# A change to a kernel

A Trainium2 kernel in raw Bass. Each change is traced through the code before it is run; then its result is given, and at the end why.

## The inputs

From the reference program:

~~~python
D_MODEL = 1024
BATCH = 1
SEQ = 1024
DEPTH = 1
GLA_HEADS = 4
GLA_KEY_DIM = D_MODEL // 2
GLA_VALUE_DIM = D_MODEL
GLA_HEAD_K = GLA_KEY_DIM // GLA_HEADS
GLA_HEAD_V = GLA_VALUE_DIM // GLA_HEADS
GATE_RANK = 16
GATE_NORMALIZER = 16.0
CHUNK = 64
POOL_GROUPS = 4
POOL_WIDTH = D_MODEL // 2
POOL_GROUP_W = POOL_WIDTH // POOL_GROUPS
POOL_OUT_GROUP_W = D_MODEL // POOL_GROUPS
POOL_WINDOWS = (2, 4, 8, 16)
N_BRANCHES = 2
D_FF = -(-8 * D_MODEL // (3 * 256)) * 256
IN_WIDTH = 2 * GLA_KEY_DIM + 2 * GLA_VALUE_DIM + 2 * GATE_RANK + POOL_WIDTH + N_BRANCHES * D_MODEL
EPS = 1e-6
ML_HEADS = 4
ML_QK = 64
ML_V = 128
ML_CONV = 4
ML_CHUNK = 64
MLA_HEADS = 8
MLA_NOPE = 64
MLA_ROPE = 32
MLA_V = 64
MLA_Q_RANK = 256
MLA_KV_RANK = 128
ROPE_THETA = 10000.0
Q_BLOCK = 128
D_FF_2 = 4 * D_MODEL
ML_WIDTH = ML_HEADS * ML_V
MLA_WIDTH = MLA_HEADS * MLA_V
MIX_WIDTH = ML_WIDTH + MLA_WIDTH
QK_COLS = 2 * ML_HEADS * ML_QK
GATE_COLS = 2 * ML_HEADS
_drawn_inputs = setup_inputs
def setup_inputs(seed=0):
    out = dict(first_inputs(seed))
    for name, value in second_inputs(seed + 1).items():
        if name != "x":
            out[name + "_2"] = value
    return out
def setup_inputs(seed=0):
    import zlib
    import numpy as np
    out = dict(_drawn_inputs(seed))
    spreads = {}
    factors = {'b_decay_fwd': 3.6,
     'b_decay_bwd': 3.493,
     'conv_b_2': 23.009,
     'q_norm_2': 6.955,
     'kv_norm_2': 4.3,
     'ml_head_norm_2': 8.0}
    for name, (base, spread) in spreads.items():
        noise = np.random.default_rng([zlib.crc32(name.encode()), seed]).standard_normal(out[name].shape)
        drawn = base * np.exp(spread * noise) if base else spread * noise
        out[name] = jnp.asarray(drawn.astype(out[name].dtype))
    for name, factor in factors.items():
        out[name] = (out[name] * factor).astype(out[name].dtype)
    return out
~~~

## The kernel

This version passes the check below. Parts that the changes do not touch are left out, as marked.

~~~python
import itertools
from contextlib import ExitStack
import concourse.bass as bass
from concourse import mybir
ALU = mybir.AluOpType
ACT = mybir.ActivationFunctionType
AX = mybir.AxisListType
F32 = mybir.dt.float32
F32R = mybir.dt.float32r
I32 = mybir.dt.int32
BF16 = mybir.dt.bfloat16
P = 128
D = 1024
T = 1024
# ... lines 15 to 40 left out
U_QKV = U_IN2 + N_IN2
U_WO2 = U_QKV + 16
U_END = U_WO2 + 2 + 2 * (KT - 2)
# ... lines 44 to 48 left out
for _i, (_name, _n) in enumerate(NORMS):
# ... lines 50 to 60 left out
IN_AT = {pr: m for m, pr in enumerate(IN_SEQ)}
# ... lines 62 to 67 left out
IN_POST = {pw: n + 1 for n, pw in enumerate((p, what) for p, r in IN_SEQ for what in in_posts(p, r))}
IN_SUM = {pw: n + 1 for n, pw in enumerate((p, w) for p in range(N_INP) for w in (1, 3, 2, 4))}
# ... lines 70 to 74 left out
for _u in range(U_END):
    if _u != U_IN and not (U_QKV <= _u < U_WO2 and (_u - U_QKV) % 4 >= 2):
# ... lines 77 to 100 left out
AT = {pr: m for m, pr in enumerate(SEQ)}
# ... lines 102 to 105 left out
POST_AT = {pw: n for n, pw in enumerate(POSTS)}
# ... lines 107 to 115 left out
    for first, versions, at, free in ((0, (1, 2, 3), [order.index(r) for r in range(7)], 7),
                                      (P2, (4, 5, 6, 7), [5, 1, 2, 0, 4, 3, 6], 7)):
# ... lines 118 to 155 left out
SEMS = ("in_sum in_hi in_lo in_product in_first in_post t_fresh t_gained "
        "p_norm pt_out w_hi w_split unit_done sq_done sq_added norm_sum norm_mean rstd_ready hi_ready lo_ready "
# ... lines 158 to 165 left out
        "vh_t s_ready pt_ready pv_ready gates_loaded norm_row mv_loaded "
# ... lines 167 to 171 left out
LATER = {"sw_sum": ("z_log", 24), "sw_hi": ("e_ready", 32), "sw_lo": ("state_step", 56),
# ... lines 173 to 189 left out
         "pt_high_out": ("z_ready", 2 * GH),
# ... lines 191 to 203 left out
def two_block_kernel(nc, A, out):
# ... lines 205 to 231 left out
    with ctx:
        def sb(name, shape, dt=F32, c=ctx):
            return c.enter_context(nc.sbuf_tensor(name, shape, dt))
        S = {n: ctx.enter_context(nc.semaphore(n)) for n in SEMS}
# ... lines 236 to 253 left out
        PS = [ctx.enter_context(nc.psum_tensor(f"ps{i}", [P, T], F32)) for i in range(4)]
# ... lines 255 to 311 left out
        def at(name, shape, kb, dt=F32):
            return nc.alloc_sbuf_tensor_at(name, shape, dt, offset=LEFT + int(kb * KB))
        LEFT = 16512
        R0 = 75.5
# ... lines 316 to 329 left out
        wsums_ = {q: [at(f"sw_sum{q}_{i}", [P, 4 * P], kb) for i, kb in enumerate(kbs)] for q, kbs in sums_at.items()}
        first_, u2a, u2b, u3_ = [at(f"s_{n}", [P, HALF], kb) for n, kb in
# ... lines 332 to 335 left out
        sqa, sqb_, ssqA, ssqB = [at(n, [P, T], R0 + kb) for n, kb in
# ... lines 337 to 354 left out
        def load_unit(sp, u, src, nk=KT, parts=None):
            if u.c >= 2:
                sp.wait_ge(S["w_split"], u.times(1, -1))
# ... lines 358 to 363 left out
        def load_head(sp, h, i, parts):
            u, nk, s = head_unit(h, i)
            if h != 1:
                sp.wait_ge(S["w_split"], u.times(1, -3 if h else -1))
# ... lines 368 to 370 left out
        def split_head(pool, h, i):
# ... lines 372 to 382 left out
            pool.tensor_tensor(lo, r, hi.bitcast(F32), ALU.subtract).then_inc(S["w_split"], 1)
# ... lines 384 to 386 left out
        def split_unit(pool, u, nk=KT, pieces=1):
# ... lines 388 to 398 left out
            ins.then_inc(S["w_split"], 1)
# ... lines 400 to 403 left out
        def split_lo(pool, u):
            pool.wait_ge(S["w_hi"], u.times(1, 1))
            pool.tensor_tensor(wlo[:, u.par, :], raw[:, u.par, :], whi[:, u.par, :].bitcast(F32), ALU.subtract)\
                .then_inc(S["w_split"], 1)
        def mm_unit(pe, u, xhi, xlo, nk=KT, wait_k=None, pair=None, to=None, ks=None, w=None, begin=True, end=True,
                    halves=(0, 1), back=-1):
            pe.wait_ge(S["w_split"], u.times(1, 1))
            if pair is not None:
                pe.wait_ge(S["unit_out"][(u.c - 1) % 2], nth(u.c - 1))
            elif u.c >= 2:
                pe.wait_ge(S["unit_out"][u.par], u.nth(back))
            out = PS[u.par if pair is None else pair] if to is None else to
            ks = ks or tuple(range(nk))
            hi, lo = w or (whi[:, u.par, :], wlo[:, u.par, :])
            for k in ks:
# ... lines 419 to 421 left out
                for n, (w, x) in enumerate(((w_h, xhi), (w_h, xlo), (w_l, xhi))):
# ... lines 423 to 434 left out
        def norm_add(dve, name, k, src=None):
            m = SQ_BASE[name] + k
            sq = stage[:, m % 2, :] if src is None else src
# ... lines 438 to 446 left out
        def sum_tokens(pe, pair, tiles):
            for c in range(C):
                for k, src in enumerate(tiles):
# ... lines 450 to 489 left out
        def no_wait(eng, k):
# ... lines 491 to 494 left out
        def store_dve(dve, u, first, before, pair=None):
# ... lines 496 to 499 left out
            dve.tensor_tensor(stage[:, u.par, :], PS[u.par if pair is None else pair][:, :], rstd[:, :],
# ... lines 501 to 509 left out
        def all_stored(eng, counts):
            for i in range(2):
                eng.wait_ge(S["stored"][i], counts[i])
# ... lines 513 to 607 left out
        squares = [at(f"x_squares{i}", [P, T], R0 + kb)[:, :] for i, kb in enumerate((0, 4, 8, 12, 56, 60))]
# ... lines 609 to 669 left out
        def lr_half(pe, b):
            pe.wait_ge(S["lr_landed"], 18)
            pe.wait_ge(S["xt_ev"], C)
            for k in range(KT):
                operand_half(pe, k, b)
                for n, x in enumerate((h1hi, h1lo)):
# ... lines 676 to 698 left out
        def in_ring(t, m):
            if m == N_IN_SEQ - 1:
                return w_end[t is wlo][:, :]
# ... lines 702 to 723 left out
        def in_single_lo(dve, i):
            u = Step(U_IN + 1 + i)
            dve.wait_ge(S["w_hi"], u.c + 1)
            dve.tensor_tensor(wlo[:, u.par, :], raw[:, i, :], whi[:, u.par, :].bitcast(F32), ALU.subtract)\
               .then_inc(S["w_split"], 2 - i)
        def single_tile(pe, i, k, halves):
            u = Step(U_IN + 1 + i)
            wh, wl = [t[:, u.par, k * P:(k + 1) * P] for t in (whi, wlo)]
            for n, (w, x) in enumerate(((wh, h1hi), (wh, h1lo), (wl, h1hi))):
# ... lines 733 to 736 left out
        def single_half(pe, b):
            pe.wait_ge(S["w_split"], U_IN + 2)
# ... lines 739 to 745 left out
        def single_second(pe):
            pe.wait_ge(S["w_split"], U_IN + 3)
# ... lines 748 to 768 left out
        def in_pair_load(sp, p):
            if p < 2:
                sp.wait_ge(S["w_split"], U_IN + 2 + p)
            else:
                sp.wait_ge(S["in_lo"], IN_AT[p - 2, 6] + 1)
            for i, c in enumerate(IN_PAIRS[p]):
# ... lines 775 to 803 left out
        def in_sum(pool, p, which):
# ... lines 805 to 812 left out
            elif which == 2:
# ... lines 814 to 817 left out
            elif which == 3:
# ... lines 819 to 839 left out
        def in_lo(eng, m):
            eng.wait_ge(S["in_hi"], m + 1)
            eng.tensor_tensor(in_ring(wlo, m), in_block(*IN_SEQ[m]), in_ring(whi, m).bitcast(F32), ALU.subtract)\
# ... lines 843 to 850 left out
        def in_product(pe, m):
# ... lines 852 to 875 left out
            for k in range(4):
                wh, wl = in_ring(whi, m)[:, k * P:(k + 1) * P], in_ring(wlo, m)[:, k * P:(k + 1) * P]
                for i, (w, x) in enumerate(((wh, hi), (wh, lo), (wl, hi))):
# ... lines 879 to 962 left out
        def in_post(dve, p, what):
            r = {"u2": 1, "u3": 2, "22": 3, "11": 4, "21": 5, "12": 6}.get(what)
            if r is None:
# ... lines 966 to 968 left out
            else:
# ... lines 970 to 975 left out
                elif what == "11":
# ... lines 977 to 1122 left out
        def gla_pe(pe):
# ... lines 1124 to 1168 left out
            def keys_values(h, d):
                pe.wait_ge(S["kdtok_ready"], 2 * h + d + 1)
                pe.wait_ge(S["vtok_ready"], 2 * h + 2)
                for i, c in enumerate(order(d)[:C - 1]):
# ... lines 1173 to 1177 left out
            def output(h):
# ... lines 1179 to 1181 left out
                for e in range(2):
                    for c in range(C):
# ... lines 1184 to 1189 left out
                        for i, (w, x) in enumerate(terms):
# ... lines 1191 to 1201 left out
            def mid_unit(h, i, amid=None):
# ... lines 1203 to 1206 left out
                elif i == 0 and h:
                    pe.wait_ge(S["o_rstd"], h)
                elif i != 2 or h:
# ... lines 1210 to 1244 left out
        def gla_act(act):
# ... lines 1246 to 1261 left out
            def values(h, half):
                act.wait_ge(S["vt_ready"], 2 * h + half + 1)
                if h:
                    act.wait_ge(S["o_ready"], 2 * h)
                act.activation(vtok[:, 4 * half:4 * half + 4, :],
                               PS[2 + half][:, :].rearrange("p (c e) -> p c e", c=4), ACT.Copy)\
                   .then_inc(S["vtok_ready"], 1)
            for h in range(GH):
                for d in range(2):
# ... lines 1271 to 1276 left out
                    for i, (ready, src, scale) in enumerate(
# ... lines 1278 to 1287 left out
                    if d == 0:
                        values(h, 0)
                        if h == 0:
                            values(h, 1)
# ... lines 1292 to 1304 left out
                    if h and d == 0:
                        values(h, 1)
# ... lines 1307 to 1498 left out
        def merge_dve(dve):
# ... lines 1500 to 1506 left out
            def pool(g):
# ... lines 1508 to 1525 left out
                for n, (t, count) in enumerate(edges):
# ... lines 1527 to 1553 left out
        def wo_sp(sp):
# ... lines 1555 to 1564 left out
            for k in range(4, KT):
                if k == 6:
                    sp.wait_ge(S["w_split"], U_WO + KT)
# ... lines 1568 to 1593 left out
        def x1_spilled(eng, k):
            eng.wait_ge(S["x1_spilled"][k % 2], 16 * (k // 2 + 1))
        def wo_act(act):
            for k in range(KT):
# ... lines 1598 to 1614 left out
                elif k < KT - 1:
# ... lines 1616 to 1704 left out
        def f1_sp(sp):
            for p in range(P2):
# ... lines 1707 to 1721 left out
                if p == P1O + 1:
                    sp.wait_ge(*count("hid_stored", 0, 32 * ((N_HID1 + 1) // 2)))
                    for n, k in enumerate((1, 3)):
# ... lines 1725 to 1866 left out
        def f1_dve(dve):
# ... lines 1868 to 1895 left out
            for which, what in enumerate(OUTS_OF_PAIR[2:]):
# ... lines 1897 to 1907 left out
        def f1_in_dve(dve, p):
# ... lines 1909 to 1926 left out
            for n, what in enumerate(OUTS_OF_PAIR[2:]):
# ... lines 1928 to 1936 left out
        def fin_ready(eng, n):
            eng.wait_ge(*count("s_post", posted(P1_LAST - 3 + n // 2, "21" if n == 6 else "12")))
# ... lines 1939 to 1983 left out
        def in2_weights_pool(pool, i):
            u = Step(U_IN2 + i)
            if i == 0:
# ... lines 1987 to 1990 left out
                pool.tensor_tensor(wlo_in2[:, :], raw_in2[:, :], whi_in2[:, :].bitcast(F32), ALU.subtract)\
                    .then_inc(S["w_split"], 1)
            else:
                split_lo(pool, u)
        def in2_weights_act(act):
            act.wait_ge(S["w_split"], U_IN2 + 1)
# ... lines 1997 to 2044 left out
        def in2_sp(sp):
            for j, t in enumerate(IN2_ORDER):
# ... lines 2047 to 2088 left out
        def in2_pe(pe):
            pe.wait_ge(*count("s_post", posted(P1_LAST - 1, "12")))
            for j in range(N_IN2):
# ... lines 2092 to 2097 left out
                if j == 8:
                    pe.wait_ge(S["g_step"], 2)
                    pe.wait_ge(S["rstd_ready"], NORM_AT["mix2"] + 1)
                    for w, row in enumerate((arow, mrow)):
# ... lines 2102 to 2199 left out
        def angles(dve, part):
# ... lines 2201 to 2213 left out
            for i, part in enumerate(TWO_PI):
# ... lines 2215 to 2220 left out
            dve.tensor_scalar(CSQ, CSQ, -PI, None, ALU.max).then_inc(S["ang_step"], 1)
        def lat_means(dve):
            for i, n in enumerate((2, 1)):
                dve.wait_ge(S["lat_sum"], i + 1)
                dve.tensor_scalar(tok(i), by_tile(PS[3 - i][:, :])[:, :, 0:1], 1.0 / (n * P), EPS,
                                  ALU.mult, ALU.add).then_inc(S["lat_mean"], 1)
                dve.wait_ge(S["lat_mean"], 3 * i + 1)
                dve.reciprocal(tok(i), tok(i)).then_inc(S["lat_mean"], 1)
                dve.wait_ge(S["lat_mean"], 3 * i + 2)
                diagonal(dve, lat_r[:, i, :], i).then_inc(S["lat_mean"], 1)
        def rope_key(dve):
            dve.wait_ge(S["rope_sin"], 1)
            dve.tensor_scalar(CS, CS, ptab[RP, 2:3], None, ALU.mult).then_inc(S["ang_step"], 1)
            dve.wait_ge(S["ang_step"], 11)
            dve.wait_ge(S["lat_loaded"], 32)
            dve.tensor_tensor(KROPE, acc[RO, 2, :], acc[RO, 0, :], ALU.mult).then_inc(S["ang_step"], 1)
            dve.tensor_tensor(acc[RO, 1, :], acc[SW, 2, :], acc[SW, 0, :], ALU.mult).then_inc(S["ang_step"], 1)
            dve.wait_ge(S["ang_step"], 13)
            dve.tensor_tensor(KROPE, KROPE, acc[RO, 1, :], ALU.add).then_inc(S["ang_step"], 1)
        def gates_sp(sp):
            sp.wait_ge(S["x_spilled"], 32)
            sp.wait_ge(S["stored"][U_IN2 % 2], stored2(0))
            sp.dma_start(CSQ.bitcast(I32), A["positions_2"].to_broadcast([64, T])).then_inc(S["mla_loaded"], 16)
            sp.dma_start(ptab, A["rope_table"]).then_inc(S["mla_loaded"], 16)
            sp.dma_start(ig, proj2[12 * P:12 * P + 4, :]).then_inc(S["gates_loaded"], 16)
            sp.dma_start(fz, proj2[12 * P + 4:12 * P + 8, :]).then_inc(S["gates_loaded"], 16)
            sp.dma_start(small[0:4, 60:61], A["b_gates_2"][:, 0:4].rearrange("a h -> h a"))\
              .then_inc(S["gates_loaded"], 16)
            sp.dma_start(small[0:4, 61:62], A["b_gates_2"][:, 4:8].rearrange("a h -> h a"))\
              .then_inc(S["gates_loaded"], 16)
        def rows_sp(sp):
            sp.wait_ge(S["g_step"], 4)
            sp.dma_start(r_d[0:4, :], rrow[0]).then_inc(S["r_stored"][0], 16)
            sp.dma_start(r_d[4:8, P:T], rrow[1][:, P:T]).then_inc(S["r_stored"][1], 16)
        def gates_act(act):
            act.wait_ge(S["gates_loaded"], 64)
            bf = small[0:4, 61:62]
            act.activation(lf, fz, ACT.Abs, bias=bf).then_inc(S["f_log"], 1)
            act.wait_ge(S["f_log"], 1)
            act.activation(lf, lf, ACT.Exp, scale=-1.0).then_inc(S["f_log"], 1)
            act.wait_ge(S["f_log"], 2)
            act.activation(lf, lf, ACT.Ln, bias=1.0).then_inc(S["f_log"], 1)
        def gates_dve(dve):
            dve.wait_ge(S["gates_loaded"], 64)
            bi, bf = small[0:4, 60:61], small[0:4, 61:62]
            dve.memset(on4, 1.0).then_inc(S["m_step"], 1)
            dve.wait_ge(S["m_step"], 1)
            dve.memset(by_tile(on4)[:, :, 0:1], 0.0).then_inc(S["m_step"], 1)
            dve.tensor_scalar(ig, ig, bi, None, ALU.add).then_inc(S["m_step"], 1)
            dve.wait_ge(S["f_log"], 1)
            dve.tensor_scalar(fz, fz, bf, 0.0, ALU.add, ALU.min).then_inc(S["m_step"], 1)
            dve.wait_ge(S["f_log"], 3)
            dve.wait_ge(S["m_step"], 4)
            dve.tensor_tensor(lf, fz, lf, ALU.subtract).then_inc(S["m_step"], 1)
            dve.wait_ge(S["m_step"], 5)
            dve.tensor_tensor_scan(mrow, lf, ig, 0.0, ALU.add, ALU.max).then_inc(S["m_step"], 1)
        def rows_dve(dve):
            dve.wait_ge(S["m_step"], 6)
            dve.tensor_tensor_scan(grow, on4, lf, 0.0, ALU.mult, ALU.add).then_inc(S["g_step"], 1)
            dve.wait_ge(S["g_step"], 1)
            dve.tensor_tensor(arow, ig, grow, ALU.subtract).then_inc(S["g_step"], 1)
            dve.tensor_tensor(rrow[0], grow, mrow, ALU.subtract).then_inc(S["g_step"], 1)
            dve.wait_ge(S["g_step"], 3)
            dve.tensor_tensor(by_tile(rrow[1])[:, 1:C, :], by_tile(rrow[0])[:, 1:C, :],
                              by_tile(mrow)[:, 0:C - 1, P - 1:P].to_broadcast([4, C - 1, P]), ALU.add)\
               .then_inc(S["g_step"], 1)
        def conv_dve(dve, t):
            dve.wait_ge(S["ml_consts"], 1)
            dve.wait_ge(*count("conv_loaded", 16))
            dve.wait_ge(S["am_t"], 1)
            for i in range(2):
                dve.wait_ge(S["r_stored"][i], 16)
            dve.tensor_scalar(cq[:, t, :], cb[:, t, 3:3 + T], col("conv_w_2", 12 + t), col("conv_b_2", t),
                              ALU.mult, ALU.add).then_inc(S["conv_step"], 1)
            for k in range(3):
                dve.wait_ge(S["conv_step"], 4 * t + k + 1)
                dve.scalar_tensor_tensor(out=cq[:, t, :], in0=cb[:, t, k:k + T],
                                         scalar=col("conv_w_2", 4 * k + t), in1=cq[:, t, :],
                                         op0=ALU.mult, op1=ALU.add).then_inc(S["conv_step"], 1)
        ROT, VTH = x4[:, 0, :], x4[:, 3, :]
# ... lines 2301 to 2307 stand in the diff
            for h in range(8):
                q0 = h * 96
                load_head(sp, h, 0, [
                    (0, 96, w_uq[:, :, q0:q0 + 96]), (96, 112, w_uq[:, :, q0 + 80:q0 + 96]),
                    (112, 128, w_uq[:, :, q0 + 64:q0 + 80])])
                load_head(sp, h, 1, [(0, P, w_ukv[:, :, h * P:(h + 1) * P])])
                if h == 2:
                    sp.wait_ge(S["unit_done"], U_QKV)
                    sp.wait_ge(S["ang_step"], 14)
                    sp.dma_start(kT[RO, :, :], KROPE.rearrange("p (o t) -> p o t", o=1).to_broadcast([32, 8, T]))\
                      .then_inc(S["kr_copied"], 16)
        def mla_pool(pool):
            for h in range(8):
                for i in range(2):
                    split_head(pool, h, i)
            pool.wait_ge(S["pv_ready"], 16)
        def turned_values(h):
            return PS[3][:, h % 2 * HALF:h % 2 * HALF + HALF]
        def vt_act(act, h):
            act.wait_ge(S["vh_t"], h + 1)
            act.activation(Vt[:, :, h, :], turned_values(h).rearrange("p (c e) -> p c e", c=C), ACT.Copy)\
               .then_inc(S["vh_tok"], 1)
        def mla_act(act):
            act.wait_ge(S["unit_done"], U_QKV)
            act.wait_ge(S["cs_moved"], 1)
            for h in range(8):
                uq, uk = Step(U_QKV + 2 * h), Step(U_QKV + 2 * h + 1)
                if h == 3:
                    act.wait_ge(S["mq_stored"], 64)
                act.wait_ge(S["unit_done"], uq.times(1, 1))
                act.activation(qT[NOPE, h, :], q_bank(h)[NOPE, :], ACT.Copy).then_inc(S["q_copied"], 1)
                if h == 7:
                    act.activation(small[:, 52:53], ones[:, 0:1], ACT.Exp)
                act.wait_ge(S["unit_done"], uk.times(1, 1))
                act.activation(kT[NOPE, h, :], PS[uk.par][NOPE, :], ACT.Copy)
                if h:
                    act.wait_ge(S["vh_t"], h)
                act.activation(VTH[RP, :], PS[uk.par][RP, :], ACT.Copy).then_inc(S["unit_out"][uk.par], 1)
                if h:
                    vt_act(act, h - 1)
            vt_act(act, 7)
            for n, (h, i) in enumerate(NQ):
                N = (i + 1) * P
                act.wait_ge(S["s_stat"], n + 1)
                act.activation(x4[:, n % 4, 0:N], x4[:, n % 4, 0:N], ACT.Exp, bias=sm(n, 0), scale=-1.0,
                               accum_out=e_sum(n)).then_inc(S["p_ready"], 1)
                if n:
                    low_copy(act, n - 1)
                if n in WEIGH:
                    mixa(act, WEIGH[n])
                if n in (36, 40, 44, 48):
                    logs_act(act, (n - 36) // 4)
                if n in (56, 58):
                    query_weights_act(act, (n - 56) // 2)
            low_copy(act, 63)
        def sm(n, what):
            c = 40 + 3 * (n % 4) + what
            return small[:, c:c + 1]
        def e_sum(n):
            c = 8 * (n // 8 % 2) + 4 * (n % 2) + n % 8 // 2
            return sm(n, 1) if n >= LAST8 else esum[:, c:c + 1]
        def cuts(n):
            N = (NQ[n][1] + 1) * P
            if N > HALF:
                return slice(0, HALF), slice(HALF, N)
# ... lines 2373 to 2378 stand in the diff
        def low_copy(act, n):
            s = cuts(n)[0]
# ... lines 2381 to 2397 stand in the diff
        e_row = at("inverse_sums", [P, P], R0 + 62)[0:8, :]
        e_rows = at("inverse_sums_by_row", [P, HALF], R0 + 30)[:, :]
        e_turned_at = PS[2][0:8, T - P:T]
        LAST8 = 56
        WEIGH = {8 * q + (14 if q % 2 else 13): q for q in range(7)}
        def mixa(act, q):
            k, t, bank = half_of(q)
            if q < 7:
                act.wait_ge(*count("o_weighed", q + 1))
            else:
                act.wait_ge(S["pv_ready"], 8 * (q + 1))
            act.activation(m2hi[:, k, t], bank, ACT.Copy).then_inc(S["mixa_hi"], 1)
        def mixa_low(dve, q):
            k, t, bank = half_of(q)
            dve.wait_ge(*count("mixa_hi", q + 1))
            dve.tensor_tensor(m2lo[:, k, t], bank, m2hi[:, k, t].bitcast(F32), ALU.subtract)\
               .then_inc(S["mixa_lo"], 1)
        def mla_dve(dve):
            dve.wait_ge(S["unit_done"], U_QKV)
            dve.wait_ge(S["ang_step"], 11)
            dve.tensor_copy(ROT[RP, :], CS).then_inc(S["cs_moved"], 1)
            dve.wait_ge(S["cs_moved"], 1)
            for h in range(8):
                uq = Step(U_QKV + 2 * h)
                q = q_bank(h)
                dve.wait_ge(S["unit_done"], uq.times(1, 1))
                if h:
                    dve.wait_ge(S["q_rope"], h)
                if h == 7:
                    dve.wait_ge(S["kr_copied"], 16)
                dve.tensor_tensor(qT[RO, h, :], q[RO, :], ROT[RO, :], ALU.mult).then_inc(S["q_a"], 1)
                dve.wait_ge(*count("q_copied", h + 1))
                dve.tensor_tensor(x4[RO, 1, :], q[SW, :], ROT[SW, :], ALU.mult).then_inc(S["unit_out"][uq.par], 1)
                dve.wait_ge(S["unit_out"][uq.par], uq.nth())
                dve.wait_ge(*count("q_a", h + 1))
                dve.tensor_tensor(qT[RO, h, :], qT[RO, h, :], x4[RO, 1, :], ALU.add).then_inc(S["q_rope"], 1)
            def normalise(n):
                N = (NQ[n][1] + 1) * P
                dve.wait_ge(S["p_ready"], n + 1)
                dve.reciprocal(sm(n, 2), sm(n, 1)).then_inc(S["rs_inv"], 1)
                dve.wait_ge(S["rs_inv"], n + 1 - LAST8)
                dve.tensor_scalar(x4[:, n % 4, 0:N], x4[:, n % 4, 0:N], sm(n, 2), None, ALU.mult)\
                   .then_inc(S["p_norm"], 1)
            def inverses(q):
                dve.wait_ge(*count("e_turned", q + 1))
                if q:
                    dve.wait_ge(*count("e_stored", 16 * q))
                dve.reciprocal(e_row, e_turned_at).then_inc(S["e_inverse"], 1)
            def weigh(q):
                bank = half_of(q)[2]
                dve.wait_ge(S["pv_ready"], 8 * (q + 1))
                dve.wait_ge(*count("e_landed", 32 * (q + 1)))
                dve.tensor_tensor(bank, bank, e_rows, ALU.mult).then_inc(S["o_weighed"], 1)
            dve.wait_ge(S["ml_consts"], 3)
            dve.wait_ge(S["q_rope"], 8)
            for n, (h, i) in enumerate(NQ):
                N = (i + 1) * P
                dve.wait_ge(S["s_ready"], n + 1)
                if n == 3:
                    dve.wait_ge(S["vh_t"], 8)
                if n >= 4:
                    dve.wait_ge(S["pt_ready"], PIECES[n - 4])
                dve.tensor_tensor_reduce(x4[:, n % 4, 0:N], PS[n % 2][:, 0:N], mask_row[:, T - N:T], -QK_SCALE, BIG,
                                         ALU.add, ALU.min, sm(n, 0)).then_inc(S["s_stat"], 1)
                if n >= 2:
                    high_copy(dve, n - 2)
                if n > LAST8:
                    normalise(n - 1)
                if n % 8 == 3 and n > 3:
                    inverses(n // 8 - 1)
                if n in WEIGH:
                    weigh(WEIGH[n])
                if n - 2 in WEIGH:
                    mixa_low(dve, WEIGH[n - 2])
            high_copy(dve, 62)
            normalise(63)
            high_copy(dve, 63)
        def mla_pe(pe):
            def turn_values(h):
                uk = Step(U_QKV + 2 * h + 1)
                pe.wait_ge(S["unit_out"][uk.par], uk.nth())
                if h > 1:
                    pe.wait_ge(S["vh_tok"], h - 1)
                if h == 0:
                    pe.wait_ge(S["lat_rstd"], 2)
                for c in range(C):
                    tr = pe.transpose(turned_values(h)[:, c * 64:(c + 1) * 64], VTH[RP, c * P:(c + 1) * P],
                                      ident[RP, RP])
                tr.then_inc(S["vh_t"], 1)
            pe.wait_ge(*count("latent_lo", 3))
            for h in range(8):
                if h == 1:
                    pe.wait_ge(S["lat_rstd"], 2)
                mm_unit(pe, Step(U_QKV + 2 * h), m2hi, m2lo, 2, to=q_bank(h), back=-2 if h else -1,
                        w=head_weights(h, 0))
                if h:
                    turn_values(h - 1)
                mm_unit(pe, Step(U_QKV + 2 * h + 1), m2hi[:, 2:3, :], m2lo[:, 2:3, :], 1, w=head_weights(h, 1))
            def scores(n):
                h, i = NQ[n]
                N = (i + 1) * P
                if i == 0:
                    pe.wait_ge(S["q_rope"], h + 1)
                if n >= 2:
                    pe.wait_ge(S["s_stat"], n - 1)
                for b in range(0, N, HALF):
                    w = min(HALF, N - b)
                    mm = pe.matmul(PS[n % 2][:, b:b + w], qT[0:96, h, i * P:(i + 1) * P],
                                   kT[0:96, h, b:b + w], start=True, stop=True)
                mm.then_inc(S["s_ready"], 1)
            def turn(n):
                if n >= LAST8:
                    pe.wait_ge(S["p_norm"], n + 1 - LAST8)
                else:
                    pe.wait_ge(S["p_ready"], n + 1)
                blocks = range(NQ[n][1] + 1)
                for low in (True, False):
                    if cuts(n)[not low] is None:
                        continue
                    if n:
                        if low:
                            pe.wait_ge(S["pt_out"], LOW_OUT[n - 1])
                        else:
                            pe.wait_ge(*count("pt_high_out", HIGH_OUT[n - 1]))
                            if n >= 10:
                                pe.wait_ge(*count("e_inverse", (n - 2) // 8))
                            if n % 8 == 1 and n > 1:
                                turn_sums(n // 8 - 1)
                    for j in [j for j in blocks if place(n) or (j < 4) == low]:
                        tr = pe.transpose(PS[2][:, place(n) + j * P:place(n) + (j + 1) * P],
                                          x4[:, n % 4, j * P:(j + 1) * P], ident[:, :])
                    tr.then_inc(S["pt_ready"], 1)
            def turn_sums(q):
                c = 8 * (q % 2)
                pe.transpose(e_turned_at, esum[:, c:c + 8], ident[:, :]).then_inc(S["e_turned"], 1)
            def values(m):
                a, i = m // C, m % C
                if m == 0:
                    pe.wait_ge(S["vh_tok"], 8)
                if a and i in (0, 4):
                    pe.wait_ge(S["mixa_lo"], 2 * a - (1, 0)[i // 4])
                pe.wait_ge(S["pt_out"], LOW_OUT[2 * m + 1])
                pe.wait_ge(*count("pt_high_out", HIGH_OUT[2 * m + 1]))
                for j in range(i + 1):
# ... lines 2542 to 2548 stand in the diff
            pe.wait_ge(S["kr_copied"], 16)
            scores(0)
            turn_values(7)
            pe.wait_ge(S["unit_out"][par(U_QKV + 1)], Step(U_QKV + 15).nth())
            scores(1)
            pe.wait_ge(S["unit_out"][par(U_QKV)], Step(U_QKV + 14).nth())
            for n in range(64):
                if n + 2 < 64:
                    scores(n + 2)
# ... lines 2558 to 2564 stand in the diff
            values(31)
        E1 = P + 1
        NU = C - 1
        q2, k2 = [stage[:, 0, :], ssq[:, :]], [stage[:, 1, :], rstd[:, :]]
        logs = [at(f"log_weights{h}", [P, T], R0 + kb)[:, :] for h, kb in enumerate((8, 40, 12, 44))]
        qw_rows, qw = [acc[:, 4, :], acc[:, 5, :]], [acc[:, h, :] for h in range(4)]
        vTm = [kT[:, h, :] for h in range(4)]
        vtok2 = at("v_by_token", [P, 4, C, E1], R0 + 80)
        kw = [at(f"weighted_keys{h}", [P, NU, 64], R0 + kb) for h, kb in enumerate((128, 130, 0, 2))]
        state = [at(f"state{a}", [P, NU, E1], 24 + 4 * a) for a in range(2)]
        num = [at(f"numerators{i}", [P, C, E1], R0 + 64 + 4.25 * i) for i in range(2)]
        hsq = [at("num_squares", [P, C, P], R0 + 72.5)[:, :, :], by_tile(acc[:, 0, :])]
        hn = [at("h_mixed0", [P, T], 24)[:, :], at("h_mixed1", [P, T], R0 + 128)[:, :]]
        omT = [at(f"out_gate{h}", [P, T], R0 + kb)[:, :] for h, kb in enumerate((32, 36, 100, 104))]
        HS = 6
        BY_BANK = ((0, 1, 2), (3, 4, 5), (6, 7))
        UP, DOWN = slice(0, 64), slice(64, 128)
        def half_head(h):
            return (UP, DOWN)[h % 2]
        def bank_of(piece, i):
            b = 2 * (piece // 2 % 2) + piece % 2
            return PS[2 + b // 2][:, b % 2 * HALF + i * E1:b % 2 * HALF + (i + 1) * E1]
        def inverse_rows(sp, q):
            sp.wait_ge(*count("e_inverse", q + 1))
            if q:
                sp.wait_ge(*count("e_landed", 32 * q))
            sp.dma_start(e_d[:, :], e_row).then_inc(S["e_stored"], 16)
            sp.wait_ge(*count("e_stored", 16 * (q + 1)))
            if q:
                sp.wait_ge(*count("o_weighed", q))
            for s in range(2):
                rows = e_d[4 * s:4 * s + 4, :].rearrange("(o r) t -> o (r t)", o=1)
                sp.dma_start(e_rows[64 * s:64 * s + 64, :], rows.to_broadcast([64, HALF])).then_inc(S["e_landed"], 16)
        def mlstm_sp(sp):
            sp.wait_ge(S["mq_stored"], 64)
            for a in range(2):
                sp.dma_start(q2[a], mq_d[a * P:(a + 1) * P, :]).then_inc(S["qk_back"], 16)
                sp.dma_start(k2[a], mq_d[(2 + a) * P:(3 + a) * P, :]).then_inc(S["qk_back"], 16)
            for i in range(2):
                sp.wait_ge(S["r_stored"][i], 16)
            sp.wait_ge(S["unit_done"], U_WO2)
            for h in range(4):
                sp.dma_start(logs[h], r_d[h:h + 1, :].to_broadcast([P, T])).then_inc(S["r_bc_loaded"][h], 16)
            for q in range(5):
                inverse_rows(sp, q)
            sp.wait_ge(S["s_ready"], 48)
            for h in range(4):
                sp.dma_start(qw_rows[h // 2][half_head(h), P:T], r_d[4 + h:5 + h, P:T].to_broadcast([64, T - P]))\
                  .then_inc(S["qw_loaded"], 16)
            for h in range(4):
                sp.dma_start(vTm[h], proj2[(4 + h) * P:(5 + h) * P, :]).then_inc(S["mv_loaded"], 16)
            for q in range(5, 7):
                inverse_rows(sp, q)
            sp.wait_ge(S["pv_ready"], 64)
            for h in range(4):
                sp.dma_start(omT[h], proj2[(8 + h) * P:(9 + h) * P, :]).then_inc(S["r_bc_loaded"][h], 16)
        def logs_act(act, h):
            act.wait_ge(*count("logs_summed", 2 * h + 2))
            act.activation(logs[h], logs[h], ACT.Exp).then_inc(S["logs_exp"], 1)
        def query_weights_act(act, a):
            act.wait_ge(S["qw_loaded"], 64)
            act.activation(qw_rows[a][:, P:T], qw_rows[a][:, P:T], ACT.Exp).then_inc(S["qw_exp"], 1)
        def turned_at(h):
            return PS[h]
        def vtok_act(act, h):
            act.wait_ge(S["mv_t"], h + 1)
            act.activation(vtok2[:, h, :, 0:P], by_tile(turned_at(h)), ACT.Copy).then_inc(S["mv_tok"], 1)
        def gate_act(act, h):
            act.wait_ge(S["r_bc_loaded"][h], 16 + 32)
            act.activation(omT[h], omT[h], ACT.Sigmoid).then_inc(S["om_sig"], 1)
        def num_copy(act, h):
            if h >= 2:
                act.wait_ge(S["h_turned"], h - 1)
            for i, blocks in enumerate(BY_BANK):
                act.wait_ge(S["ho_ready"], 3 * h + i + 1)
                src = bank_of(3 * h + i + 1, 0)
                n = len(blocks) * E1
                bank = PS[2 + (3 * h + i + 1) // 2 % 2][:, (3 * h + i + 1) % 2 * HALF:(3 * h + i + 1) % 2 * HALF + n]
                act.activation(num[h % 2][:, blocks[0]:blocks[-1] + 1, :], bank.rearrange("p (c e) -> p c e", e=E1), ACT.Copy)\
                   .then_inc(S["num_copied"], 1)
# ... lines 2645 to 2711 left out
        def weighted_keys(dve, h):
            dve.wait_ge(*count("kt_turned", h // 2 + 1))
            dve.wait_ge(*count("logs_exp", h + 1))
            if h == 2:
                dve.wait_ge(S["pv_ready"], 62)
# ... lines 2717 to 2815 left out
        def turn_v(pe, h):
# ... lines 2817 to 2819 left out
            if h == 2:
                pe.wait_ge(S["pt_out"], LOW_OUT[63])
                pe.wait_ge(*count("pt_high_out", HIGH_OUT[63]))
# ... lines 2823 to 2853 left out
        def numerators(pe, h):
# ... lines 2855 to 2857 left out
            for i, blocks in enumerate(BY_BANK):
# ... lines 2859 to 2871 left out
        def turn_out(pe, h):
# ... lines 2873 to 2875 left out
            elif h == 1:
# ... lines 2877 to 2882 left out
        def mlstm_pe(pe):
# ... lines 2884 to 2893 left out
            mm_unit(pe, Step(U_WO2), m2hi, m2lo, ks=(4, 5), end=False)
# ... lines 2895 to 2898 left out
            mm_unit(pe, Step(U_WO2), m2hi, m2lo, ks=(6, 7), begin=False, end=False)
# ... lines 2900 to 2907 left out
        xt = [[stage[:, i, HALF:T] for i in range(2)],
              [at(f"x_turned{i}", [P, HALF], R0 + kb)[:, :] for i, kb in enumerate((32, 34, 36, 38, 52, 54, 0, 126))]]
        def step_of(t, n):
            return KT * t + n
        def wo2_sp(sp):
            for n, (j, t) in enumerate(TILES2):
                if n < 2:
                    continue
                load_unit(sp, Step(U_WO2 + n), w_out2[:, :, j * P:(j + 1) * P])
# ... lines 2917 to 2921 left out
        def wo2_pe(pe):
# ... lines 2923 to 2936 left out
            first, second = Step(U_WO2), Step(U_WO2 + 1)
# ... lines 2938 to 2943 left out
            for n in range(2, len(TILES2)):
                j, t = TILES2[n]
                mm_unit(pe, Step(U_WO2 + n), m2hi, m2lo, halves=(t,), wait_k=between[n] if n in between else None)
# ... lines 2947 to 2952 left out
        def half_sum(pe, t):
            m = SQ_BASE[PM[t]] + (KT, KT - 2)[t] - 1
            for i, src in enumerate((ssq[:, HT[t]], stage[:, m % 2, 0:HALF])):
# ... lines 2956 to 2984 left out
        def wo2_act(act):
            def tile(n):
                j, t = TILES2[n]
                u = Step(U_WO2 + n)
# ... lines 2989 to 2991 left out
                if t is None:
# ... lines 2993 to 3186 left out
        def pair_weights(sp, p):
# ... lines 3188 to 3190 left out
            elif p >= 2 and p not in (P2, P2 + 1):
# ... lines 3192 to 3194 left out
            for i, c0 in enumerate(cols_):
# ... lines 3196 to 3205 left out
        def weight_sums(pool, p, which):
# ... lines 3207 to 3216 left out
            elif which == 2:
# ... lines 3218 to 3224 left out
            elif p == P2:
# ... lines 3226 to 3254 left out
        def weight_lo(eng, m):
# ... lines 3256 to 3259 left out
            eng.wait_ge(*count("sw_hi", parted(m)))
            if m and low_on_dve(m) != low_on_dve(m - 1):
                eng.wait_ge(*count("sw_lo", parted(m - 1)))
            eng.tensor_tensor(wslo[ring(m)][:, 0:n], weight_block(p, r), wshi[ring(m)][:, 0:n].bitcast(F32),
# ... lines 3264 to 3273 left out
        def operand_ready(pe, p, r):
# ... lines 3275 to 3277 left out
            elif r in (0, 4) or p < P2 and r == 6:
                pe.wait_ge(*(count if p < P2 else count2)("b_lo", {0: 4, 4: 8, 6: 12}[r]))
            elif p < P2:
                pe.wait_ge(*count("t_lo", {3: 4, 1: 8, 2: 12, 5: 16}[r]))
            elif p > P2:
                pe.wait_ge(*count2("t_lo", PARTED.index(r) + 1))
            elif r == 6:
# ... lines 3285 to 3336 left out
        def product(pe, m):
# ... lines 3338 to 3350 left out
            for k in range(n):
                wh, wl = wshi[ring(m)][:, k * P:(k + 1) * P], wslo[ring(m)][:, k * P:(k + 1) * P]
                for i, (w, x) in enumerate(((wh, hi), (wh, lo), (wl, hi))):
# ... lines 3354 to 3388 left out
        def operand_load(sp, w, r):
            c = w - 1 if w < 4 else w - 4
            first = LAST[w] + 1
            if r == 0:
# ... lines 3393 to 3399 left out
                elif w == 1:
# ... lines 3401 to 3479 left out
        def f2_sp(sp):
            x3_sp(sp, 0, 2)
            sp.wait_ge(S["w_split"], U_END)
# ... lines 3483 to 3712 left out
        def end_squares(act, p):
            t = p - N_PAIR + 4
            act.wait_ge(*count("s_post", posted(p, "12")))
            for i, k in enumerate(OUT2[t]):
# ... lines 3717 to 3791 left out
        def end_sum(pe, h):
            pe.wait_ge(S["sq_added"], POST + 8)
            pe.wait_ge(*count("s_post", posted(P2_LAST, "11")))
            for n, src in enumerate((ssqe[:, HT[h]], block_square(2 + h))):
# ... lines 3796 to 3848 left out
        def _(sp):
# ... lines 3850 to 3859 left out
            for j in range(2):
                load_unit(sp, Step(U_WO2 + j), w_out2[:, :, j * P:(j + 1) * P])
# ... lines 3862 to 3866 left out
        def _(pool):
# ... lines 3868 to 3876 left out
            for j in range(2):
                split_unit(pool, Step(U_WO2 + j), pieces=4)
            mlstm_pool(pool)
            for n in range(2, len(TILES2)):
                split_lo(pool, Step(U_WO2 + n))
# ... lines 3882 to 3954 left out
~~~

## The check

Each version is built for the chip and then run in the instruction-level simulator with its race detector on. The run must end, and the outputs must be finite and agree with the reference within bounds. A version can fail by a data race, a semaphore race, a deadlock, NaN or inf, wrong values, a read of memory that it has not written, or a refusal by the build. The simulator fills memory that was never written with NaN and refuses most reads of bytes that still belong to an earlier tile. The race detector takes semaphore waits and drains, with what follows from them, as order. Queue order serves between TensorE's matmuls and transposes, except in the row-tile case below; on another engine it does not order a compute instruction's write after an earlier compute instruction's read, whatever the distance. It also counts as data races, when nothing orders them, two engines on one PSUM bank and 32-partition quadrant, reads included; two matmuls from different row tiles of one tiling mode into one bank and quadrant; and two Pool instructions in which different Q7 cores both read or both write the same 16 partitions, the cores being counted from each operand's start partition. A wait on an engine's compute instruction covers its earlier compute instructions. Most reads of SBUF or PSUM bytes last written under another tensor's name are refused, padding included.

## Change 1, to the kernel above

~~~diff
--- before.py
+++ after.py
@@ -2301,7 +2301,7 @@
         QK_SCALE = 96.0 ** -0.5
         qT = acc
         NQ = [(2 * a + s, i) for a in range(4) for i in range(C) for s in range(2)]
-        turned_p = [at(f"p_turned{n}", [P, T], kb)[:, :] for n, kb in enumerate((R0, R0 + 32, R0 + 4, R0 + 36))]
+        turned_p = [at(f"p_turned{n}", [P, T], kb)[:, :] for n, kb in enumerate((R0, R0 + 32, R0 + 4, R0 + 36, 32, 36))]
         def q_bank(h):
             return PS[h % 2 * 2]
         def mla_sp(sp):
@@ -2373,6 +2373,14 @@
             return (slice(0, N), None) if n % 2 == 0 else (None, slice(HALF, HALF + N))
         def place(n):
             return HALF if NQ[n][1] < 4 and n % 2 else 0
+        SIX = 24
+        PLACE_OF = [n % 4 if n < SIX else (4, 5, 0, 1, 2, 3)[(n - SIX) % 6] for n in range(64)]
+        USED_BY = [max((k for k in range(n) if PLACE_OF[k] == PLACE_OF[n]), default=None) for n in range(64)]
+        def place_free(eng, n):
+            if USED_BY[n] is not None:
+                eng.wait_ge(S["pv_ready"], USED_BY[n] + 1)
+            elif n >= SIX:
+                eng.wait_ge(S["w_split"], U_WO2 + 2)
         LOW_OUT = list(itertools.accumulate(int(cuts(n)[0] is not None) for n in range(64)))
         HIGH_OUT = list(itertools.accumulate(int(cuts(n)[1] is not None) for n in range(64)))
         PIECES = list(itertools.accumulate(sum(c is not None for c in cuts(n)) for n in range(64)))
@@ -2381,17 +2389,15 @@
             if s is None:
                 return
             act.wait_ge(S["pt_ready"], PIECES[n] - (cuts(n)[1] is not None))
-            if n >= 4:
-                act.wait_ge(S["pv_ready"], n - 3)
-            act.activation(turned_p[n % 4][:, s], PS[2][:, s], ACT.Copy).then_inc(S["pt_out"], 1)
+            place_free(act, n)
+            act.activation(turned_p[PLACE_OF[n]][:, s], PS[2][:, s], ACT.Copy).then_inc(S["pt_out"], 1)
         def high_copy(dve, n):
             s = cuts(n)[1]
             if s is None:
                 return
             dve.wait_ge(S["pt_ready"], PIECES[n])
-            if n >= 4:
-                dve.wait_ge(S["pv_ready"], n - 3)
-            dve.tensor_copy(turned_p[n % 4][:, s], PS[2][:, s]).then_inc(S["pt_high_out"], 1)
+            place_free(dve, n)
+            dve.tensor_copy(turned_p[PLACE_OF[n]][:, s], PS[2][:, s]).then_inc(S["pt_high_out"], 1)
         def half_of(q):
             t = slice(q % 2 * HALF, q % 2 * HALF + HALF)
             return 4 + q // 2, t, PS[3][:, t]
@@ -2542,7 +2548,7 @@
                     for s in range(2):
                         c = place(2 * m + s) + j * P
                         mm = pe.matmul(PS[3][64 * s:64 * s + 64, i * P:(i + 1) * P], Vt[:, j, 2 * a + s, :],
-                                       turned_p[(2 * m + s) % 4][:, c:c + P], start=(j == 0), stop=(j == i))
+                                       turned_p[PLACE_OF[2 * m + s]][:, c:c + P], start=(j == 0), stop=(j == i))
                         if j == i:
                             mm.then_inc(S["pv_ready"], 1)
             pe.wait_ge(S["unit_out"][par(U_QKV)], Step(U_QKV + 12).nth())
@@ -2558,7 +2564,10 @@
                 turn(n)
                 if n >= 62:
                     turn_keys(pe, n - 62)
-                if n % 2 and n > 1:
+                if n % 2 and 1 < n < SIX + 2 or n == 63:
+                    values(n // 2 - 1)
+                elif n > SIX and n % 4 == 1:
+                    values(n // 2 - 2)
                     values(n // 2 - 1)
             turn_v(pe, 0)
             turn_v(pe, 1)
~~~

### Trace

**Step 1. The hunks in order.**
- Hunk 1: `turned_p` gets two more [P, T] fp32 buffers of 4 KiB, at kb 32 and 36. The old four stay at R0, R0+32, R0+4, R0+36.
- Hunk 2: `SIX`, `PLACE_OF`, `USED_BY` and `place_free` are new. Waits touch `pv_ready` and `w_split`.
- Hunk 3: `low_copy` (ACT) and `high_copy` (DVE) swap the wait `n - 3` for `place_free`, and the index `n % 4` for `PLACE_OF[n]`.
- Hunk 4: `values` reads `turned_p[PLACE_OF[2 * m + s]]`.
- Hunk 5: the PE order changes. From n = 26 on, `values` runs two at a time at n % 4 == 1, and once at 63.

**Step 2. The tables by hand.**
n = 0..23: place n % 4. For n = 0..3 `USED_BY` is None and n < SIX, so there is no wait. For n = 4..23 the wait is n - 4 + 1 = n - 3, as before.
n = 24: place 4, `USED_BY` None, waits `w_split` for U_WO2 + 2. n = 25: place 5, same wait.
n = 26, 27, 28, 29: places 0, 1, 2, 3, used by 20, 21, 22, 23, waits 21, 22, 23, 24.
n = 30: place 4, used by 24, wait 25. From there the wait is n - 5.
Last: 60→4, 61→5, 62→0, 63→1; 58→2, 59→3. The old map gave 60→0, 61→1, 62→2, 63→3. So the last user of each old place has changed.

**Step 3. Is each `values(m)` run exactly once and in order?**
n = 3: values(0); n = 5: values(1); n = 25: values(11). n = 27: 27 < 26 is false and 27 % 4 = 3, so nothing. n = 29: values(12), values(13). n = 33: 14, 15. n = 61: 28, 29. n = 63: values(30). After the loop: values(31). All 32 appear in order, so `pv_ready` ends at 64.

**Step 4. Can the delayed values starve the copies?**
`turn(n)` waits at most for the copies up to n - 1, each piece for those of its half. turn(29) needs copy(28), which waits `pv_ready` 23; values(11) at n = 25 gave 24. turn(33) needs at most copy(32), which waits 27; n = 29 gave 28. In general turn(4k+5) needs at most copy(4k+4), wait 4k - 1, with 4k issued. turn(63) needs copy(62), wait 57, with 60 given at n = 61. values(31) needs copy(63), wait 58. No cycle arises here.

**Step 5. Does `weigh` or `mixa_lo` close a cycle with the later values?**
`weigh(q)` runs at DVE trip 8q + 13 or 8q + 14 and waits `pv_ready` 8q + 8. PE gives that at n = 8q + 9, whose scores need only `s_stat` 8q + 10. That is reached before the weigh.
`values(8a)` now sits at n = 16a + 5 and waits `mixa_lo` 2a - 1, which DVE makes at trip 16a - 1. `values(8a + 4)` sits at 16a + 13 and waits 2a, made at DVE trip 16a + 8. PE has issued scores well past both, so these waits drain.

**Step 6. The new buffers at kb 32..40.**
The guard is `w_split` U_WO2 + 2, met once the Pool has split output units 0 and 1. This fits `raw` (2 × 4 KiB) lying there, but its declaration is left out. The printed Pool order is `mla_pool`, ending at `pv_ready` 16, then `split_unit(pool, Step(U_WO2 + j), pieces=4)`. PE reaches 16 at n = 17 without needing tile 24, so the guard can be met.
The next load of that kind is in `wo2_sp`, for n ≥ 2. `mlstm_sp` ends behind `sp.wait_ge(S["pv_ready"], 64)`; if `wo2_sp` follows it, as the names suggest, the loads come after every read. `state` ends before 32 (28 + 3612 bytes), and `hn[0]` covers 24..28. No printed buffer collides.

**Step 7. Are the columns read the columns written?**
n = 24: i = 4, N = 640, `cuts` gives 0:512 and 512:640; values(12) reads j = 0..4, columns 0..639. n = 33: i = 0, odd, `place` is HALF, `high_copy` writes from 512, and the read starts at 512. Writer and reader share `PLACE_OF[n]`, so the name is the same as well.

**Step 8. Who takes the old places after the last tile?**
`kw` lies at R0 + 128, R0 + 130, R0 + 0 and R0 + 2, each 7 × 64 × 4 = 1792 bytes. `kw[2]` covers R0 bytes 0..1791 and `kw[3]` covers 2048..3839. Both lie inside `turned_p[0]`, R0..R0 + 4 KiB.
`omT[0]` and `omT[1]` lie at R0 + 32 and R0 + 36, over places 1 and 3, and load behind `pv_ready` 64. Those two are covered.

**Step 9. Is `kw[2]` guarded against tile 62?**
The guard in `weighted_keys` is `if h == 2: dve.wait_ge(S["pv_ready"], 62)`. Before the change the last user of place 0 was tile 60, whose read ends at `pv_ready` 61, so 62 covered it.
Now tile 62 uses place 0. It has i = 7, N = 1024, so ACT writes columns 0:512 and DVE writes 512:1024. Its reads are the s = 0 matmuls of values(31), and they signal `pv_ready` 63. Columns 0..447 are the bytes of `kw[2]`.
Value 62 is reached at the end of values(30), at PE trip n = 63. values(31) comes later in the queue.

**Step 10. Do the other waits of `weighted_keys(2)` cover it?**
`kt_turned` ≥ 2 comes from `turn_keys(pe, 1)` at n = 63, before values(30) and so before values(31). `logs_exp` ≥ 3 comes from ACT's `logs_act` at n = 44, far earlier. Neither implies `pv_ready` 63.
DVE's own `high_copy(63)` is ordered after turn(63) only, not after values(31). The DVE order between `mla_dve` and `weighted_keys(2)` is left out. A step there behind `pv_ready` 64, such as `mixa_low` of half 7, would cover the write. But the explicit wait for 62 would then be idle, so it looks like the tight guard.
DVE's write of `kw[2]` is therefore not ordered after PE's read of `turned_p[0]`.

**Step 11. Weighing.**
No deadlock was found, and the new places look guarded. The fault is that tile 62 now lies in place 0, while the constant 62 in `weighted_keys` belonged to the map n % 4. DVE's write of `kw[2]` at R0 should meet values(31) reading tile 62 at the same bytes, a race if nothing orders the two. Wrong values or a foreign-name read are possible consequences, but the race is expected to be reported first. What remains uncertain is an unseen DVE wait ahead of it.

Verdict before the run: it fails with a data race (chance of passing: 10 in 100).

### Result

The version read memory that it had not written, or went out of bounds.

~~~text
RuntimeError: Attempt to read data for sbuf tensor p_turned0_162 (id: 162) accessed memory that's potentially conflicting with
  - weighted_keys2_177 (line 313, 
~~~

## Why change 1 failed

Another version passed the same check. Against the failing version:

~~~diff
--- before.py
+++ after.py
@@ -2374,7 +2374,7 @@
         def place(n):
             return HALF if NQ[n][1] < 4 and n % 2 else 0
         SIX = 24
-        PLACE_OF = [n % 4 if n < SIX else (4, 5, 0, 1, 2, 3)[(n - SIX) % 6] for n in range(64)]
+        PLACE_OF = [n % 4 if n < SIX else (4, 5, 2, 3, 0, 1)[(n - SIX) % 6] for n in range(64)]
         USED_BY = [max((k for k in range(n) if PLACE_OF[k] == PLACE_OF[n]), default=None) for n in range(64)]
         def place_free(eng, n):
             if USED_BY[n] is not None:
~~~

The message names the pair: a read of `p_turned0` met bytes now held by `weighted_keys2`. `PLACE_OF` gives tile 62 the index (62 - 24) % 6 = 2, which is place 0, at R0. `kw[2]` also starts at R0 and is 7 × 64 × 4 = 1792 bytes long, so it covers columns 0..447 of that place.

The only printed guard tied to those reads is `if h == 2: dve.wait_ge(S["pv_ready"], 62)`. Count 62 comes from tile 61, in values(30). Tile 62 is read in values(31) and signals 63. DVE could therefore write `kw[2]` first, and a later values(31) matmul, the likely reader, was refused. The deciding rule, that most reads of bytes last written under another name are refused, is the check's and shows in the message.

In the original kernel, tile 62 sat in place 2 and tile 60 was the last in place 0. Its reads end at 61, so the wait for 62 covered them.

The repair's `(4, 5, 2, 3, 0, 1)` sends tile 62 to place 2 and leaves tile 58 last in place 0, ending at 59. That cures the overlap. A chip could be harmed too: PE could multiply weighted keys as probabilities.

The trace in hindsight. Steps 8 to 10 reached the cause: tile 62 in place 0, its reads ending at 63, the guard at 62. The false step is 11: "the race is expected to be reported first". It assumed, without checking, that nothing orders the two. The check's text refuses most reads of bytes last written under another name. `pv_ready` 62 frees DVE while values(31) still has j = 0..7 to run on tile 62, and `turn_v(pe, 1)`, ahead of values(31), waits for `kw_made` 4: a write of `kw[2]` ordered ahead of a read of columns 0..447 meets exactly that refusal. Step 11 named this outcome and ranked it second; the two buffers have different names, as `at(f"weighted_keys{h}"` and `at(f"p_turned{n}"` show.

Step 5 has a smaller error: "`values(8a)` now sits at n = 16a + 5" holds for a = 2 and 3 only. For a = 1, values(8) runs at n = 19, in the old rhythm; its wait for `mixa_lo` 1 is met from DVE trip 15, so the conclusion stands.

To carry over. When a rotation of buffers is renumbered, list the last user of each old place and compare its completion count with every constant wait that guards a later tensor over those bytes. Where that tensor has another name and can be written before the last read, weigh a refused read against a reported race.
